# A change to a kernel

A Trainium2 kernel in raw Bass. Each change is traced through the code before it is run; then its result is given, and at the end why.

## The inputs

From the reference program:

~~~python
D_MODEL = 1024
BATCH = 1
SEQ = 128
DEPTH = 2
DEC_BATCH = 1
DEC_SEQ = 512
PAST_LEN = 128
GRID_W = 64
HEAD_DIM = 64
N_HEADS = D_MODEL // HEAD_DIM
H_RET = N_HEADS // 2
H_NA = N_HEADS - H_RET
RET_DK = HEAD_DIM
RET_DV = HEAD_DIM
RET_CHUNK = 128
WIN_R = 8
WIN_C = 16
NA_QB = 16
NA_KBW = NA_QB + WIN_C
NA_NCB = GRID_W // NA_QB
MLA_HEADS = N_HEADS
MLA_Q_LORA = 384
MLA_KV_LORA = 256
MLA_NOPE = 64
MLA_ROPE = 32
MLA_V = 64
MLA_SCALE = (MLA_NOPE + MLA_ROPE) ** -0.5
ROPE_BASE = 10000.0
D_FF = 4 * D_MODEL
Q_BLOCK = 128
N_A_LAYERS = (DEPTH + 1) // 2
N_C_LAYERS = DEPTH // 2
EPS = 1e-6
NEG_INF = -1e30
AC_IN = 2 * H_RET * RET_DK + 2 * H_RET * RET_DV + 3 * H_NA * HEAD_DIM
AC_OUT = H_RET * RET_DV + H_NA * HEAD_DIM
C_IN = MLA_Q_LORA + MLA_KV_LORA + MLA_ROPE
kernel_name = 'hybrid_retention_na_mla_flow_step'
~~~

The reference program's inputs, by name, type and shape:

~~~text
x_prompt: float32 [1, 128, 1024]
x_sample: float32 [1, 512, 1024]
state_ret_fwd: float32 [1, 1, 8, 64, 64]
state_ret_bwd: float32 [1, 1, 8, 64, 64]
cache_na_k: float32 [1, 1, 8, 128, 64]
cache_na_v: float32 [1, 1, 8, 128, 64]
cache_mla_ckv: float32 [1, 1, 128, 256]
cache_mla_kpe: float32 [1, 1, 128, 32]
c: float32 [1, 1024]
c_ctx: float32 [1024]
w_ada: float32 [2, 1024, 6144]
b_ada: float32 [2, 6144]
norm_gains: float32 [2, 4, 1024]
w_mlp_in: float32 [2, 1024, 4096]
w_mlp_out: float32 [2, 4096, 1024]
w_in_ac: float32 [1, 1024, 3584]
w_out_ac: float32 [1, 1024, 1024]
ret_decay_fwd: float32 [1, 8]
ret_decay_bwd: float32 [1, 8]
na_rpb: float32 [1, 8, 15, 31]
w_in_c: float32 [1, 1024, 672]
mla_q_norm: float32 [1, 384]
mla_kv_norm: float32 [1, 256]
w_uq: float32 [1, 384, 1536]
w_uk: float32 [1, 256, 1024]
w_uv: float32 [1, 256, 1024]
w_out_c: float32 [1, 1024, 1024]
~~~

## The kernel

This version passes the check below. Parts that the changes do not touch are left out, as marked.

~~~python
from contextlib import ExitStack
import concourse.bass as bass
from concourse import mybir
F32 = mybir.dt.float32
F32R = mybir.dt.float32r
ALU = mybir.AluOpType
ACT = mybir.ActivationFunctionType
AX = mybir.AxisListType
P = 128
D = 1024
KD = D // P
TL, TC = 512, 128
T = TL + TC
NP = 128
HALF = T // 2
ROWS, GRID_W = 8, 64
BLK = P // ROWS
NB = TL // P
# ... lines 19 to 21 left out
KW = 32
NKEY = KW * ROWS
RPB_R, RPB_C = 15, 31
KQ, KKV = 3, 2
ROPE = 32
DFF = 4096
CH = 8
NCH = DFF // (CH * P)
EPS = 1e-6
MLA_SCALE = 96 ** -0.5
# ... lines 32 to 35 left out
SHIFT1, SCALE1, GATE1, SHIFT2, SCALE2, GATE2 = range(6)
A1, G1, A2, G2 = range(4)
ROW_GAIN, ROW_C, ROW_CTX, ROW_QN, ROW_KVN, VROWS = 0, 64, 72, 80, 83, 85
NORMS = (("in0", KD), ("y0a", KD), ("in0m", KD), ("y0m", KD), ("in1", KD), ("cq", KQ), ("ckv", KKV),
         ("y1a", KD), ("in1m", KD), ("y1m", KD))
STAGES = (("ac", 20, "units", "a"), ("rv", 4, "values", ""), ("nv", 4, "values", ""), ("out0", 8, "sweeps", "a"),
          ("up00", 8, "half0", "a"), ("down00", 8, "half0", "d"), ("up00b", 8, "half1", "a"),
          ("down00b", 8, "half1", "d"), ("up01", 8, "units", "a"),
          ("down01", 8, "units", "d"), ("up02", 8, "units", "a"), ("down02", 8, "units", "d"),
          ("up03", 8, "units", "a"), ("down03", 8, "sweeps", "d"),
          ("in_c", 6, "sweeps", "a"), ("uq", 8, "heads", "ad"), ("uk", 2, "keys", "a"), ("uv", 2, "values", ""),
# ... lines 47 to 51 left out
TILES = {name: n for name, n, _, _ in STAGES}
KIND = {name: kind for name, _, kind, _ in STAGES}
PIECES = tuple((name, 2 * n - 2 if kind == "sweeps" else n) for name, n, kind, _ in STAGES)
UNITS = tuple((name, {"units": n, "half0": n, "half1": n, "sweeps": 2 * n, "heads": 2 * n, "keys": 4 * n, "values": 0}[kind], who)
              for name, n, kind, who in STAGES)
def first_of(table):
    out, at = {}, 0
# ... lines 59 to 66 left out
    for _, n, who in UNITS:
# ... lines 68 to 74 left out
    if KIND[name] in ("half0", "half1"):
# ... lines 76 to 81 left out
def unit_piece(name, u):
    n = TILES[name]
    if KIND[name] == "heads":
        return u // 2
    if KIND[name] == "keys":
        return u // 4
    return u if KIND[name] == "units" or u < n else u - 2
# ... lines 89 to 94 left out
NORM_AT = first_of(NORMS)
NORM_NO = {name: n for n, (name, _) in enumerate(NORMS)}
NORM_K = dict(NORMS)
ADD_AT = {name: sum(k - 2 for _, k in NORMS[:n]) for n, (name, _) in enumerate(NORMS)}
PIECE_AT = first_of(PIECES)
UNIT_AT = first_of(UNITS)
EVAC = evacuations()
ADA = {}
MOD_NO = {"in0": 0, "in0m": 1, "in1": 2, "in1m": 3}
# ... lines 104 to 117 left out
OPS = 2 * KD
IN_C = (3, 4, 5, 0, 1, 2)
GROUPS = tuple((0, j) for j in range(4, 12)) + tuple((1, j) for j in range(12))
# ... lines 121 to 126 left out
RES8, MOD8 = {1: (0, 1), 2: (2, 3), 3: (4, 5), 4: (6, 7)}, {6: (0, 1, 2), 7: (3, 4, 5)}
# ... lines 128 to 131 left out
    n, end = OPS * (G_AC if layer == 0 else G_MLP0), OPS * (G_MLP0 if layer == 0 else G_ALL)
# ... lines 133 to 135 left out
    for at, (name, u) in enumerate(units):
# ... lines 137 to 146 left out
def build(nc, i, o):
    top = ExitStack()
    with top:
        def sem(name):
            return top.enter_context(nc.semaphore(name))
# ... lines 152 to 160 left out
        ps = top.enter_context(nc.psum_tensor("ps", [P, 8, 512], F32))
        def first_bank(g):
            if UNIT_AT["uq"] <= g < UNIT_AT["out1"]:
                return 2 * ((g - UNIT_AT["uq"]) % 3)
            return 2 * (g % 2)
        def pair(g, rows=slice(0, P)):
            b = first_bank(g)
            return ps[rows, b:b + 2, 0:HALF]
        def single(g, rows=slice(0, P)):
            return ps[rows, first_bank(g), 0:HALF]
        def half(s):
            return slice(HALF * s, HALF * (s + 1))
        def two(ap):
            return ap.rearrange("p (n c) -> p n c", n=2)
        xT = sb("xT", [P, KD, T])
# ... lines 176 to 179 left out
        vecT = sb("vecT", [P, VROWS])
        badaT = sb("badaT", [P, 2, 48])
        mod = sb("mod", [P, 2, 48, 2])
        coef = sb("coef", [P, 2, 4, KD, 2])
# ... lines 184 to 190 left out
        nt = sb("nt", [P, 2, T])
# ... lines 192 to 222 left out
        hM_hi, hM_lo, r32, s2, h2_hi, h2_lo, yT = lay(
            0, ("hM_hi", [P, KD, T], F32R), ("hM_lo", [P, KD, T], F32R), ("r32", [P, 2, T], F32), ("s2", [P, 2, T], F32),
            ("h2_hi", [P, CH, T], F32R), ("h2_lo", [P, CH, T], F32R), ("yT", [P, KD, T], F32))
        qm, km, vm, ck_hi, ck_lo, rope, kmas, ckn = lay(
            0, ("qm", [P, NH_MLA, T], F32), ("km", [P, NH_MLA, T + NP], F32), ("vm", [P, 6, D], F32),
            ("ck_hi", [P, KKV, T + NP], F32R), ("ck_lo", [P, KKV, T + NP], F32R), ("rope", [P, T], F32),
            ("kmas", [P, T + NP], F32), ("ckn", [P, KKV, T + NP], F32))
        [cT] = lay(40, ("cT", [P, 6, T], F32))
        pastc, tokc, rt = lay(60, ("pastc", [P, 288], F32), ("tokc", [P, 288], F32), ("rt", [P, 2, T], F32))
        cq_hi, cq_lo = lay(88, ("cq_hi", [P, KQ, T], F32R), ("cq_lo", [P, KQ, T], F32R))
# ... lines 233 to 252 left out
        unit_done, act_evac, dve_evac = sem("unit_done"), sem("act_evac"), sem("dve_evac")
# ... lines 254 to 258 left out
        sq_done, added, sums_done, root_done, rs_ready, rstd_done = [
            [sem(f"{n}{s}") for s in range(2)]
            for n in ("sq_done", "added", "sums_done", "root_done", "rs_ready", "rstd_done")]
        x_done, h_full, h_hi_done, h_lo_done = [
            [sem(f"{n}{s}") for s in range(2)] for n in ("x_done", "h_full", "h_hi_done", "h_lo_done")]
# ... lines 264 to 271 left out
        bias_zero, bm_done, past_t, past_out, nk_t, nk_out, nvs_done = [
            sem(n) for n in ("bias_zero", "bm_done", "past_t", "past_out", "nk_t", "nk_out", "nvs_done")]
        na_s, na_max, na_e, na_p, na_t, na_pt, na_pv, na_out = [
            sem(n) for n in ("na_s", "na_max", "na_e", "na_p", "na_t", "na_pt", "na_pv", "na_out")]
        o_hi_done, o_lo_done = sem("o_hi_done"), sem("o_lo_done")
        h2_hi_done, h2_lo_done = sem("h2_hi_done"), sem("h2_lo_done")
        cn_full, cn_hi, cn_lo = sem("cn_full"), sem("cn_hi"), sem("cn_lo")
# ... lines 279 to 284 stand in the diff
        m_s, m_e, m_pv, m_sum, m_out, sum_a, sum_b = [
            sem(n) for n in ("m_s", "m_e", "m_pv", "m_sum", "m_out", "sum_a", "sum_b")]
        y_t, y_out, y_scaled, y_used, xN_first, xN_done = [
            sem(n) for n in ("y_t", "y_out", "y_scaled", "y_used", "xN_first", "xN_done")]
        class Chain:
            def __init__(self, engine, name):
                self.engine, self.sem, self.n, self.at = engine, sem(name), 0, 0
            def link(self, instruction):
                self.n += 1
                instruction.then_inc(self.sem, 1)
                self.engine.wait_ge(self.sem, self.at + self.n)
# ... lines 296 to 329 left out
            return mats[name][:, :, P * j:P * (j + 1)]
        def sums_at(name, s):
# ... lines 332 to 337 stand in the diff
            for name, k in PIECES:
                if PIECE_AT[name] <= n < PIECE_AT[name] + k:
                    if name == "in_c" and IN_C[piece_tile(name, n - PIECE_AT[name])] == 5:
# ... lines 341 to 343 left out
        def piece_used(n):
            name = [x for x, k in PIECES if PIECE_AT[x] <= n][-1]
            j = n - PIECE_AT[name]
            if name in ("rv", "nv"):
                return v_done, j + 1 + 4 * (name == "nv")
            if name == "uv":
                return vm_done, 6 * (j + 1)
            if name == "uk":
                return unit_done, UNIT_AT["uk"] + 4 * (j + 1)
            if name == "uq":
                return unit_done, UNIT_AT["uq"] + 2 * j + 2
            if KIND[name] == "sweeps" and j >= TILES[name] - 2:
                return unit_done, UNIT_AT[name] + j + 3
            return unit_done, UNIT_AT[name] + j + 1
        def act_split(act, n):
            if n >= PIECE_AT["end"]:
                return
            width = piece_width(n)
            act.wait_ge(w_in[n % STAGE], 16 * (n // STAGE + 1))
            if n >= 2:
                used, count = piece_used(n - 2)
                act.wait_ge(used, count)
            nc.scalar.activation(w_hi[:, n % 2, 0:width], stage[:, n % STAGE, 0:width], ACT.Copy)\
                .then_inc(w_hi_done, 1)
        def dve_split(dve, n):
            if n >= PIECE_AT["end"]:
                return
            width = piece_width(n)
# ... lines 372 to 384 stand in the diff
                .then_inc(ada_in[n % ADA_RING], 16)
# ... lines 386 to 401 left out
        def _(sp):
# ... lines 403 to 528 left out
        def _(pe):
# ... lines 530 to 559 left out
            def sum_squares(name, s):
                at, n, out = NORM_AT[name], NORM_K[name], sums_at(name, s)
                pe.wait_ge(sq_done[s], at + 1)
                if n > 2:
                    pe.wait_ge(added[s], ADD_AT[name] + n - 2)
                for b, tokens in enumerate(blocks(s)):
                    mm(out[:, b:b + 1], rstd[:, tokens], ones[:, 0:1], start=b == 0, stop=False)
                pe.wait_ge(sq_done[s], at + n)
                for b, tokens in enumerate(blocks(s)):
                    last = mm(out[:, b:b + 1], sq[:, (n - 1) % 2, tokens], ones[:, 0:1], start=False, stop=b == 2)
                last.then_inc(sums_done[s], 1)
            def spread_root(name, s):
                no, out = NORM_NO[name], spread(name, s)
                pe.wait_ge(rs_ready[s], no + 1)
                for b, (a, c) in enumerate(((0, 0), (P, 0), (2 * P, HALF - 2 * P))):
                    w = min(P, HALF - a)
                    last = mm(out[:, a:a + w], rs[:, no % 2, 3 * s + b:3 * s + b + 1].to_broadcast([P, P]),
                              ident[:, P - w:P], start=True, stop=True)
                last.then_inc(rstd_done[s], 1)
# ... lines 579 to 833 left out
            def mlp(layer):
                y_name, x_name = f"y{layer}a", f"in{layer}m"
                base = 40 * layer
                for name, c in mlp_stages(layer):
                    s = unit_tile(name, 0)[1] if c == 0 else None
                    for u in range(16 if c == NCH - 1 and name[0] == "d" else 8):
                        at = u + 8 * (name[0] == "d")
                        if name[0] == "u":
                            unit(name, u, KD, P, hM_hi, hM_lo, ready=h_ready(x_name, s) if c == 0 and u == 0 else None,
                                 beside=sums_beside(y_name, x_name, 1, 9, at) if s == 0 else None)
                        else:
                            def ready(k, j):
# ... lines 846 to 857 left out
            def ada_beside(layer, name, u):
                _, steps = ADA[layer]
# ... lines 860 to 866 left out
            def past_keys():
                pe.wait_ge(mla_in, 16 * 3)
                for k in range(KKV):
                    nc.tensor.transpose(ps[:, 6, P * k:P * (k + 1)], pastc[:, P * k:P * (k + 1)], ident[:])
                nc.tensor.transpose(ps[0:ROPE, 7, 0:P], pastc[:, 256:288], ident[:]).then_inc(pc_t, 1)
# ... lines 872 to 882 stand in the diff
                     ready=h_ready("in1", s) if u in (0, 6) else None,
                     beside=beside[u] if u in beside else sums_beside("y0m", "in1", 1, 4, u))
            def latent_sums():
# ... lines 886 to 899 stand in the diff
                        .then_inc(tok_t, 1)
            g0, n0 = UNIT_AT["uk"], PIECE_AT["uk"]
# ... lines 902 to 1078 left out
        def _(act):
# ... lines 1080 to 1089 left out
            def square_root(name, s, features):
                no = NORM_NO[name]
                act.wait_ge(sums_done[s], no + 1)
                if no >= 2:
                    act.wait_ge(rstd_done[s], no - 1)
                f(rs[:, no % 2, 3 * s:3 * s + 3], sums_at(name, s), ACT.Sqrt, scale=1.0 / features, bias=eps[:])\
# ... lines 1096 to 1102 stand in the diff
                square(name, s, u % 8, yT[:, j, half(s)])
            def x_square(name, s, r, k):
                act.wait_ge(x_done[s], KD * r + k + 1)
                square(name, s, k, xT[:, k, half(s)])
            def norm_beside(y_name, x_name, s, r, at, residuals, last, operands):
                if at == 0:
                    square_root(y_name, s, D)
                for k in residuals.get(at, ()):
                    x_square(x_name, s, r, k)
                if at == last:
# ... lines 1113 to 1121 stand in the diff
                if n >= 2:
                    act.wait_ge(mod_t, n - 1)
                f(modrow_a[:, n % 2, :], ps[0:2, n % 2, 0:ADA_W], ACT.Copy).then_inc(modrow_done, 1)
            act.wait_ge(rows_out, 1)
            f(cexp[:], vecT[:, ROW_C:ROW_C + 16], ACT.Exp, scale=-1.0).then_inc(c_exp, 1)
# ... lines 1127 to 1132 left out
            for k in range(KD):
                square("in0", 1, k, xT[:, k, half(1)])
            mod_rows(6)
            square_root("in0", 0, D)
# ... lines 1137 to 1142 stand in the diff
            def row_copy(p, bank):
# ... lines 1144 to 1150 stand in the diff
                last.then_inc(act_evac, 1)
                if j in GATE_AT:
                    m = GATE_AT.index(j)
                    act.wait_ge(act_evac, EVAC[8 + m][0])
# ... lines 1155 to 1159 left out
                if j == 5:
                    act.wait_ge(decay_in, 16 * 3)
                    f(lg[:, 0, :], dec[:], ACT.Exp, scale=LN2).then_inc(decay_exp, 1)
                if j == 8:
                    act.wait_ge(decay_arg, 1)
                    f(lg[:, 2, :], lg[:, 1, :], ACT.Ln).then_inc(decay_exp, 1)
# ... lines 1166 to 1175 stand in the diff
                if h:
                    act.wait_ge(d_used, h)
                f(dmat[:, h % 4, :], dist[:], ACT.Exp, scale=out_lg[:, h:h + 1])
                f(dback[:], dist[:], ACT.Exp, scale=back_lg[:, h:h + 1]).then_inc(d_exp, 1)
# ... lines 1180 to 1248 left out
            def up(name, u, v):
                g, (j, s) = UNIT_AT[name] + u, unit_tile(name, u)
                cols = slice(0, T) if s is None else half(s)
                act.wait_ge(unit_done, g + 1)
                if v >= 2:
                    act.wait_ge(h2_lo_done, v - 1)
                if s is None:
                    f(two(r32[:, v % 2, :]), pair(g), ACT.Relu).then_inc(act_evac, 1)
                else:
                    f(r32[:, v % 2, cols], single(g), ACT.Relu).then_inc(act_evac, 1)
                act.wait_ge(act_evac, EVAC[g][0])
                f(h2_hi[:, j, cols], r32[:, v % 2, cols], ACT.Square).then_inc(h2_hi_done, 1)
# ... lines 1261 to 1268 stand in the diff
                    f(yT[:, j, half(s)], single(g), ACT.Copy).then_inc(act_evac, 1)
            def ada_beside(layer, name, u):
                _, steps = ADA[layer]
                if ("copy", name, u) in steps:
                    row_copy(steps["copy", name, u], 6)
            def mlp(layer):
                y_name, x_name, v = f"y{layer}a", f"in{layer}m", 40 * layer
                for name, c in mlp_stages(layer):
                    early = c == 0 and unit_tile(name, 0)[1] == 0
                    for u in range(16 if c == NCH - 1 and name[0] == "d" else 8):
# ... lines 1279 to 1298 stand in the diff
            def past_copies():
                act.wait_ge(pc_t, 1)
                for k in range(KKV):
                    f(ckn[:, k, TL:TL + NP], ps[:, 6, P * k:P * (k + 1)], ACT.Copy)
                act.wait_ge(km_zero, 3)
                f(kmas[64:96, TL:TL + NP], ps[0:ROPE, 7, 0:P], ACT.Copy).then_inc(pc_out, 1)
            for u in range(12):
                g, (j, s) = UNIT_AT["in_c"] + u, unit_tile("in_c", u)
                j = IN_C[j]
                if u == 0:
                    y_square("y0m", "down03", 15)
                    for k in (6, 7):
                        operand("in1", 0, k, hM_hi)
# ... lines 1312 to 1330 stand in the diff
                if j < KQ:
                    act.wait_ge(act_evac, EVAC[g][0])
                    square("cq", s, (u - 3) % 3, cT[:, j, half(s)])
                elif u >= 10:
                    act.wait_ge(act_evac, EVAC[g][0])
# ... lines 1336 to 1340 left out
            square_root("ckv", 1, KKV * P)
            act.wait_ge(act_evac, EVAC[UNIT_AT["in_c"] + 11][0])
# ... lines 1343 to 1379 stand in the diff
                f(k_hi[e][64:96, 0:TL], turned, ACT.Copy)
                f(k_hi[e][64:96, TL:T], plain, ACT.Copy, scale=0.0)
# ... lines 1382 to 1440 left out
            for p in range(MLA_PAIRS):
                for i in range(10):
# ... lines 1443 to 1449 left out
                    if p and i == 8:
# ... lines 1451 to 1457 stand in the diff
            y_square("y1m", "down13", 15)
            square_root("y1m", 1, D)
            for k in range(KD):
                act.wait_ge(y_t, k + 1)
                src = ps[:, 2 * (k % 2):2 * (k % 2) + 2, :].rearrange("p n c -> p (n c)")[:, 0:T]
                f(ytok[:, :, P * k:P * (k + 1)], src.rearrange("p (b f) -> p b f", b=5), ACT.Copy).then_inc(y_out, 1)
        @block.vector
        def _(dve):
            chain = Chain(dve, "dve_chain")
            link = chain.link
            tt, ts, stt = nc.vector.tensor_tensor, nc.vector.tensor_scalar, nc.vector.scalar_tensor_tensor
            def root(name, s):
                no = NORM_NO[name]
                dve.wait_ge(root_done[s], no + 1)
                nc.vector.reciprocal(rs[:, no % 2, 3 * s:3 * s + 3], rs[:, no % 2, 3 * s:3 * s + 3])\
                    .then_inc(rs_ready[s], 1)
# ... lines 1474 to 1494 stand in the diff
                dve.wait_ge(rstd_done[s], NORM_NO["y1m"] + 1)
# ... lines 1496 to 1499 left out
            def last_tile(k, s, done):
                link(scaled(k, s))
                for out, y, x in result_parts(k, s):
                    last = tt(out, y, x, ALU.add)
                last.then_inc(done, 1)
            def coefficients(layer, part):
                which = {SCALE1: A1, GATE1: G1, SCALE2: A2, GATE2: G2}.get(part)
# ... lines 1507 to 1513 left out
            def mod_columns(c):
                dve.wait_ge(mod_t, c + 1)
                cols = ps[:, 2 + c % 2, 0:4].rearrange("p (j g) -> p j g", g=2)
# ... lines 1517 to 1522 left out
            def mod_pair(p, bank):
                layer, first = GROUPS[2 * p]
                dve.wait_ge(row_t, p + 1)
                cols = ps[:, bank, :].rearrange("p (j c) -> p j c", j=4)
                for h in range(2):
                    at = slice(4 * (first + h), 4 * (first + h) + 4)
# ... lines 1529 to 1576 left out
            root("in0", 0)
            root("in0", 1)
# ... lines 1579 to 1584 stand in the diff
            y, w, ln, z, z2, s, big, out = [lg[:, n, :] for n in range(8)]
            back = lg[:, 0, 0:8]
            def decay_start():
                dve.wait_ge(decay_exp, 1)
                link(ts(w, y, -1.0, 1.0, ALU.mult, ALU.add))
                ts(w, w, 1e-30, None, ALU.max).then_inc(decay_arg, 1)
# ... lines 1591 to 1617 left out
            pair_at = {11: 0, 17: 1}
# ... lines 1619 to 1625 stand in the diff
                    mod_pair(pair_at[n], 6)
# ... lines 1627 to 1634 left out
                if n - 2 in GATE_AT:
                    m = GATE_AT.index(n - 2)
                    dve.wait_ge(g_exp, m + 1)
                    link(ts(nt[:, m % 2, :], nt[:, m % 2, :], 1.0, None, ALU.add))
# ... lines 1639 to 1645 stand in the diff
                link(nc.vector.tensor_reduce(mean, src, AX.X, ALU.add))
                link(ts(mean, mean, -1.0 / HD, None, ALU.mult))
                return tt(dst, src, mean[:, :, None].to_broadcast([P, mean.shape[1], HD]), ALU.add)
            for b in range(5):
                src = ps[:, V_BANKS[b], :]
# ... lines 1651 to 1657 stand in the diff
                link(tt(dmat[:, h % 4, :], dmat[:, h % 4, :], dback[:], ALU.min))
                diagonal = two(dmat[:, h % 4, :])[:, :, 384:512]
                tt(diagonal, diagonal, ident[:, None, :].to_broadcast([P, 2, P]), ALU.add).then_inc(d_used, 1)
# ... lines 1661 to 1717 left out
            def na_rowmin(t, e):
# ... lines 1719 to 1723 left out
                add = bm[:, n % 2, e, :] if b < NB else bm[:, 0, 0, NKEY:NKEY + NP]
# ... lines 1725 to 1744 left out
            for t in range(1, N_NA + 4):
# ... lines 1746 to 1748 left out
                for e in range(2):
                    if t <= N_NA:
# ... lines 1751 to 1763 stand in the diff
                    root(x[0], s)
                for k in tiles.get(at, ()):
                    modulate(*x, s, k)
            def project_out(layer):
# ... lines 1768 to 1777 stand in the diff
                ops, steps = ADA[layer]
                for name, c in mlp_stages(layer):
                    early = c == 0 and unit_tile(name, 0)[1] == 0
                    for u in range(16 if c == NCH - 1 and name[0] == "d" else 8):
                        if early and name[0] == "u" and u == 0:
# ... lines 1783 to 1795 stand in the diff
                            dve.wait_ge(act_evac, EVAC[g][0])
                            link(tt(s2[:, v % 2, cols], r32[:, v % 2, cols], r32[:, v % 2, cols], ALU.mult))
                            v += 1
                            dve.wait_ge(h2_hi_done, v)
# ... lines 1800 to 1812 stand in the diff
                        else:
                            y_, p_ = yT[:, j, half(s)], single(g)
                        if c == 0:
                            nc.vector.tensor_copy(y_, p_).then_inc(dve_evac, 1)
                        else:
                            tt(y_, y_, p_, ALU.add).then_inc(dve_evac, 1)
# ... lines 1819 to 1824 stand in the diff
                        modulate("in1", 1, A1, SHIFT1, 0, k)
# ... lines 1826 to 1855 stand in the diff
                        last = tt(nt[:, k, half(s)], cT[:, KQ + k, half(s)], spread("ckv", s), ALU.mult)
                    link(last)
                    gain = vecT[:, ROW_KVN + k:ROW_KVN + k + 1]
                    ts(ckn[:, k, 0:TL], nt[:, k, 0:TL], gain, None, ALU.mult)
                    ts(ckn[:, k, TL + NP:T + NP], nt[:, k, TL:T], gain, None, ALU.mult).then_inc(cn_full, 1)
                dve.wait_ge(act_evac, EVAC[UNIT_AT["in_c"] + 11][0])
                tt(rt[0:ROPE, 0, 0:TL], cT[0:ROPE, 5, 0:TL], rope[0:ROPE, 0:TL], ALU.mult)
                link(tt(rt[0:ROPE, 1, 0:TL], cT[ROPE:64, 5, 0:TL], rope[ROPE:64, 0:TL], ALU.mult))
                tt(kmas[64:96, 0:TL], rt[0:ROPE, 0, 0:TL], rt[0:ROPE, 1, 0:TL], ALU.add).then_inc(km_rope, 1)
            for h in range(NH_MLA):
# ... lines 1866 to 1884 stand in the diff
                dve.wait_ge(c_s, g + 1)
# ... lines 1886 to 1915 left out
            def inverse(bank, c):
                cols = slice(P * c, P * (c + 1))
# ... lines 1918 to 1930 left out
            for p in range(MLA_PAIRS):
                for i in range(8):
# ... lines 1933 to 1946 left out
                    if p and i == 7:
# ... lines 1948 to 1954 stand in the diff
            for c in range(4):
# ... lines 1956 to 1970 left out
        def _(pool):
            sub = nc.gpsimd.tensor_tensor
# ... lines 1973 to 1986 left out
            def add_square(name, s, k):
# ... lines 1988 to 1991 left out
                    pool.wait_ge(added[s], ADD_AT[name] + k - 1)
# ... lines 1993 to 1999 stand in the diff
                    add_square("in0", s, k)
# ... lines 2001 to 2013 left out
            def bias_window(h, u):
                at = bias[:, h, u:u + 1]
# ... lines 2016 to 2028 left out
            def norm_beside(x_name, s, at, residuals, tiles):
                for k in residuals.get(at, ()):
                    add_square(x_name, s, k)
                for k in tiles.get(at, ()):
                    low_part(x_name, s, k, hM_hi, hM_lo)
            def sweeps(y_name, x_name):
# ... lines 2035 to 2045 left out
            sweeps("y0m", "in1")
# ... lines 2047 to 2053 left out
            nc.gpsimd.memset(rope[96:P, TL:T], 0.0).then_inc(km_zero, 1)
            pool.wait_ge(km_zero, 3)
            for u in range(6):
                norm_beside("in1", 1, u, RES6, MOD6)
            for k in range(3, KD):
# ... lines 2059 to 2071 stand in the diff
            pool.wait_ge(stored, 16 * 6)
            pool.wait_ge(qrope_done, NH_MLA)
# ... lines 2074 to 2127 left out
    part = np.arange(P)
# ... lines 2129 to 2140 left out
        first = int(np.clip(b * BLK - 8, 0, GRID_W - KW))
# ... lines 2142 to 2152 left out
    rope = np.concatenate([cos, sin, cos * MLA_SCALE, sin * MLA_SCALE]).astype(np.float32)
# ... lines 2154 to 2176 left out
~~~

## The check

Each version is built for the chip and then run in the instruction-level simulator with its race detector on. The run must end, and the outputs must be finite and agree with the reference within bounds. A version can fail by a data race, a semaphore race, a deadlock, NaN or inf, wrong values, a read of memory that it has not written, or a refusal by the build. The simulator fills memory that was never written with NaN and refuses most reads of bytes that still belong to an earlier tile.

## Change 1, to the kernel above

~~~diff
--- before.py
+++ after.py
@@ -279,6 +279,7 @@
         pc_t, pc_out, tok_t, tok_out, kmas_done, km_rope, qrope_done, vm_done, vm_out, km_zero = [
             sem(n) for n in ("pc_t", "pc_out", "tok_t", "tok_out", "kmas_done", "km_rope", "qrope_done", "vm_done",
                              "vm_out", "km_zero")]
+        q_plain = sem("q_plain")
         c_s, c_max, c_t, c_row = [sem(n) for n in ("c_s", "c_max", "c_t", "c_row")]
         a_s, a_max, r_t, r_copy, pe_rows, hh_done, qb_nope, qb_pe = [
             sem(n) for n in ("a_s", "a_max", "r_t", "r_copy", "pe_rows", "hh_done", "qb_nope", "qb_pe")]
@@ -332,6 +333,9 @@
             return ps[:, 7 - s, 480:483]
         def spread(name, s):
             return ps[:, 7 - s if name == "ckv" else 4 + s, 0:HALF]
+        def norm_place(name, s, k):
+            n = 2 * (k % 2) + s if name == "in0" else k % 4
+            return nt[:, n // 2, HALF * (n % 2):HALF * (n % 2 + 1)]
         def blocks(s):
             return [slice(HALF * s + a, HALF * s + a + P) for a in (0, P, HALF - P)]
         def piece_width(n):
@@ -372,13 +376,8 @@
             dve.wait_ge(w_hi_done, n + 1)
             nc.vector.tensor_tensor(w_lo[:, n % 2, 0:width], stage[:, n % STAGE, 0:width],
                                     w_hi[:, n % 2, 0:width].bitcast(F32), ALU.subtract).then_inc(w_lo_done, 1)
-        def next_piece(name, u):
-            following = [x for x, _, _, _ in STAGES][[x for x, _, _, _ in STAGES].index(name) + 1:]
-            if u + 1 < dict((x, n) for x, n, _ in UNITS)[name]:
-                n, m = unit_piece(name, u + 1), unit_piece(name, u)
-                new = n >= TILES[name] or KIND[name] != "sweeps" or u + 1 < TILES[name]
-                return PIECE_AT[name] + n if new and n != m else None
-            return PIECE_AT[following[0]] if following else None
+        def split_after(g):
+            return [n + 2 for n in range(PIECE_AT["end"] - 2) if piece_used(n) == (unit_done, g + 1)]
         def load_ada(queue, n):
             src = i["w_ada"][0].rearrange("(k p) m -> p k m", p=P)
             queue.dma_start(ada_a[:, n % ADA_RING], src[:, :, ADA_W * n:ADA_W * (n + 1)])\
@@ -872,11 +871,8 @@
             def query_sums():
                 pe.wait_ge(pc_out, 1)
                 sum_squares("cq", 0)
-            def query_spread():
-                spread_root("cq", 0)
-                spread_root("cq", 1)
-            beside = {6: {0: past_keys}, 8: {0: query_sums}, 9: {4: lambda: sum_squares("cq", 1)},
-                      10: {4: query_spread}}
+            beside = {6: {0: past_keys}, 7: {0: query_sums}, 8: {0: lambda: spread_root("cq", 0)},
+                      9: {4: lambda: sum_squares("cq", 1)}, 10: {0: lambda: spread_root("cq", 1)}}
             for u in range(12):
                 j, s = unit_tile("in_c", u)
                 unit("in_c", u, KD, 64 if IN_C[j] == 5 else P, hM_hi, hM_lo,
@@ -886,14 +882,14 @@
                 sum_squares("ckv", 0)
                 sum_squares("ckv", 1)
             for h in range(NH_MLA):
-                ready = (lambda k, j: pe.wait_ge(cn_lo, k + 1)) if h == 0 else None
+                ready = (lambda k, j: pe.wait_ge(cn_lo, KQ + k + 1)) if h == 0 else None
                 unit("uq", h, KQ, P, cq_hi, cq_lo, ready=ready, base=P * (h % 2), wide=2 * P,
                      beside={2: latent_sums} if h == 0 else None)
                 if h == 1:
                     spread_root("ckv", 0)
                     spread_root("ckv", 1)
                 if h == 6:
-                    pe.wait_ge(cn_lo, KQ + KKV)
+                    pe.wait_ge(cn_lo, 2 * KQ + KKV)
                     for k in range(KKV):
                         nc.tensor.transpose(ps[:, 6, P * k:P * (k + 1)], ckn[:, k, TL + NP:T + NP], ident[:])
                     nc.tensor.transpose(ps[:, 7, 0:ROPE], cT[0:ROPE, 5, TL:T], ident[0:ROPE, 0:ROPE])\
@@ -1096,7 +1092,7 @@
                     .then_inc(root_done[s], 1)
             def operand(name, s, k, out):
                 act.wait_ge(h_full[s], KD * MOD_NO[name] + k + 1)
-                f(out[:, k, half(s)], nt[:, k % 2, half(s)], ACT.Copy).then_inc(h_hi_done[s], 1)
+                f(out[:, k, half(s)], norm_place(name, s, k), ACT.Copy).then_inc(h_hi_done[s], 1)
             def y_square(name, stage, u):
                 j, s = unit_tile(stage, u)
                 act.wait_ge(dve_evac, EVAC[UNIT_AT[stage] + u][1])
@@ -1113,9 +1109,8 @@
                     square_root(x_name, s, D)
                 for k in operands.get(at, ()):
                     operand(x_name, s, k, hM_hi)
-            def split_next(name, u):
-                n = next_piece(name, u)
-                if n is not None:
+            def split(name, u):
+                for n in split_after(UNIT_AT[name] + u):
                     act_split(act, n)
             def mod_rows(n):
                 act.wait_ge(ada_done, n + 1)
@@ -1137,6 +1132,7 @@
             square_root("in0", 1, D)
             mod_rows(7)
             act_split(act, 0)
+            act_split(act, 1)
             for k in range(KD):
                 for s in range(2):
                     operand("in0", s, k, hA_hi)
@@ -1144,7 +1140,7 @@
                 act.wait_ge(ada_red, p + 1)
                 f(ada_rows[p], ps[:, bank, :], ACT.Copy).then_inc(row_out, 1)
             for j in range(20):
-                act_split(act, j + 1)
+                act_split(act, j + 2)
                 act.wait_ge(unit_done, j + 1)
                 dst, scale = ((oT, 1.0), (kT, HD ** -0.5), (gate, 1.0), (oT[:, 4:KD], HD ** -0.5), (kn, 1.0))[j // 4]
                 last = f(two(dst[:, j % 4, 0:T]), pair(j), ACT.Copy, scale=scale)
@@ -1166,10 +1162,9 @@
                 if j == 11:
                     act.wait_ge(decay_arg, 2)
                     f(kdec[:], kdec[:], ACT.Exp).then_inc(decay_exp, 1)
-            for n in range(21, 29):
+            row_copy(2, 1)
+            for n in range(22, 30):
                 act_split(act, n)
-                if n == 21:
-                    row_copy(2, 1)
             def head_decays(h):
                 if h >= 4:
                     act.wait_ge(qe_done, (h - 4) // 2 + 1)
@@ -1261,8 +1256,8 @@
             def project_out(layer):
                 name, y_name, x_name = f"out{layer}", f"y{layer}a", f"in{layer}m"
                 for u in range(16):
-                    split_next(name, u)
                     norm_beside(y_name, x_name, 0, 2 * layer, u - 8, RES8, 5, MOD8)
+                    split(name, u)
                     g, (j, s) = UNIT_AT[name] + u, unit_tile(name, u)
                     act.wait_ge(unit_done, g + 1)
                     square(y_name, s, u % 8, single(g))
@@ -1279,20 +1274,20 @@
                         if early and name[0] == "u" and u == 0:
                             for k in (6, 7):
                                 operand(x_name, 0, k, hM_hi)
-                        split_next(name, u)
                         if early:
                             norm_beside(y_name, x_name, 1, 2 * layer, u + 8 * (name[0] == "d"), RES16, 9, MOD16)
                         ada_beside(layer, name, u)
-                        if name[0] == "u":
-                            up(name, u, v)
-                            v += 1
-                        elif c == NCH - 1:
+                        if c == NCH - 1 and name[0] == "d":
                             if u:
                                 y_square(f"y{layer}m", name, u - 1)
                             if layer == 0:
                                 norm_beside("y0m", "in1", 0, 1, u - 8, RES8, 5, MOD8)
                             elif u == 8:
                                 square_root("y1m", 0, D)
+                        split(name, u)
+                        if name[0] == "u":
+                            up(name, u, v)
+                            v += 1
             head_pair_high(7)
             project_out(0)
             mlp(0)
@@ -1312,19 +1307,20 @@
                 if u == 6:
                     for k in range(3, KD):
                         operand("in1", 1, k, hM_hi)
-                split_next("in_c", u)
                 if u < 6:
                     norm_beside("y0m", "in1", 1, 1, u, RES6, 4, MOD6)
+                if u == 6:
+                    past_copies()
                 if u == 7:
-                    past_copies()
+                    square_root("cq", 0, KQ * P)
+                if u in (9, 11):
+                    s_ = u // 11
+                    for k in range(KQ):
+                        act.wait_ge(cn_full, KQ * s_ + k + 1)
+                        f(cq_hi[:, k, half(s_)], nt[:, k % 2, half(s_)], ACT.Copy).then_inc(cn_hi, 1)
                 if u == 9:
-                    square_root("cq", 0, KQ * P)
-                if u == 10:
                     square_root("cq", 1, KQ * P)
-                if u == 11:
-                    for k in range(KQ):
-                        act.wait_ge(cn_full, k + 1)
-                        f(cq_hi[:, k, :], nt[:, k % 2, :], ACT.Copy).then_inc(cn_hi, 1)
+                split("in_c", u)
                 act.wait_ge(unit_done, g + 1)
                 m = 64 if j == 5 else P
                 f(cT[0:m, j, half(s)], single(g, slice(0, m)), ACT.Copy).then_inc(act_evac, 1)
@@ -1343,37 +1339,33 @@
             f(kmas[64:96, TL + NP:T + NP], cT[0:ROPE, 5, TL:T], ACT.Copy).then_inc(km_rope, 1)
             for h in range(NH_MLA):
                 g = UNIT_AT["uq"] + h
-                if h % 2 == 0:
-                    act_split(act, PIECE_AT["uq"] + h // 2 + 1)
+                split("uq", h)
                 act.wait_ge(unit_done, g + 1)
                 if h == 0:
-                    act.wait_ge(cn_lo, KQ)
-                f(two(qm[0:64, h, :]), pair(g, slice(0, 64)), ACT.Copy, scale=MLA_SCALE)
-                f(two(qm[96:P, h, :]), pair(g, slice(64, 96)), ACT.Copy, scale=MLA_SCALE).then_inc(act_evac, 1)
+                    act.wait_ge(cn_lo, 2 * KQ)
+                f(two(qm[96:P, h, :]), pair(g, slice(64, 96)), ACT.Copy, scale=MLA_SCALE).then_inc(q_plain, 1)
+                f(two(qm[0:64, h, :]), pair(g, slice(0, 64)), ACT.Copy, scale=MLA_SCALE).then_inc(act_evac, 1)
                 if h == 1:
                     act.wait_ge(pc_out, 1)
                     for k in range(KKV):
-                        act.wait_ge(cn_full, KQ + k + 1)
+                        act.wait_ge(cn_full, 2 * KQ + k + 1)
                         f(ck_hi[:, k, :], ckn[:, k, :], ACT.Copy).then_inc(cn_hi, 1)
                 if h == 7:
                     act.wait_ge(tok_t, 1)
                     f(tokc[:, 0:256], ps[:, 6, 0:256], ACT.Copy)
                     f(tokc[:, 256:288], ps[:, 7, 0:ROPE], ACT.Copy).then_inc(tok_out, 1)
-            act_split(act, PIECE_AT["uk"] + 1)
             act.wait_ge(tok_out, 1)
             act.wait_ge(stored, 16 * 6)
             act.wait_ge(qrope_done, NH_MLA)
             act.wait_ge(km_rope, 2)
             for m in range(8):
                 g = UNIT_AT["uk"] + m
-                if m == 4:
-                    act_split(act, PIECE_AT["uv"])
+                split("uk", m)
                 act.wait_ge(unit_done, g + 1)
                 for s in range(2):
                     src = ps[64 * s:64 * s + 64, first_bank(g):first_bank(g) + 2, 0:384]
                     last = f(km[0:64, 2 * m + s, :].rearrange("p (n c) -> p n c", n=2), src, ACT.Copy)
                 last.then_inc(act_evac, 1)
-            act_split(act, PIECE_AT["uv"] + 1)
             def rounded_sides(e):
                 act.wait_ge(vm_done, 6 * (e + 1))
                 plain, turned = km[64:96, 0, TL:T], km[64:96, 0, 0:TL]
@@ -1451,7 +1443,8 @@
                         pair_high(p - 1)
                     if p == MLA_PAIRS - 1 and i == 3:
                         act.wait_ge(r_t, NH_MLA)
-                        act_split(act, PIECE_AT["out1"])
+                        for n in range(2):
+                            act_split(act, PIECE_AT["out1"] + n)
             pair_high(MLA_PAIRS - 1)
             project_out(1)
             mlp(1)
@@ -1474,21 +1467,25 @@
             def residual(name, layer, which, r, s, k):
                 first, cols = KD * r, half(s)
                 dve.wait_ge(rstd_done[s], NORM_NO[name] + 1)
-                if k >= 2:
-                    dve.wait_ge(x_done[s], first + k - 1)
-                link(tt(nt[:, k % 2, cols], yT[:, k, cols], spread(name, s), ALU.mult))
+                if k >= 4:
+                    dve.wait_ge(x_done[s], first + k - 3)
+                place = norm_place(name, s, k)
+                link(tt(place, yT[:, k, cols], spread(name, s), ALU.mult))
                 for a, b, g in HALVES[s]:
-                    last = stt(xT[:, k, a:b], nt[:, k % 2, a:b], coef[:, layer, which, k, g:g + 1],
+                    last = stt(xT[:, k, a:b], place[:, a - HALF * s:b - HALF * s], coef[:, layer, which, k, g:g + 1],
                                xT[:, k, a:b], ALU.mult, ALU.add)
                 last.then_inc(x_done[s], 1)
             def modulate(name, layer, which, shift, s, k):
                 cols = half(s)
                 dve.wait_ge(rstd_done[s], NORM_NO[name] + 1)
-                if k >= 2:
-                    dve.wait_ge(h_lo_done[s], KD * MOD_NO[name] + k - 1)
-                link(tt(nt[:, k % 2, cols], xT[:, k, cols], spread(name, s), ALU.mult))
+                back = 2 if name == "in0" else 4
+                if k >= back:
+                    dve.wait_ge(h_lo_done[s], KD * MOD_NO[name] + k - back + 1)
+                place = norm_place(name, s, k)
+                link(tt(place, xT[:, k, cols], spread(name, s), ALU.mult))
                 for a, b, g in HALVES[s]:
-                    last = ts(nt[:, k % 2, a:b], nt[:, k % 2, a:b], coef[:, layer, which, k, g:g + 1],
+                    part = place[:, a - HALF * s:b - HALF * s]
+                    last = ts(part, part, coef[:, layer, which, k, g:g + 1],
                               mod[:, layer, 8 * shift + k, g:g + 1], ALU.mult, ALU.add)
                 last.then_inc(h_full[s], 1)
             def scaled(k, s):
@@ -1579,6 +1576,7 @@
             mod_columns(6)
             mod_columns(7)
             dve_split(dve, 0)
+            dve_split(dve, 1)
             for k in range(KD):
                 for s in range(2):
                     modulate("in0", 0, A1, SHIFT1, s, k)
@@ -1619,7 +1617,7 @@
             ops_at = {n: (5 * (n - 1), 5) for n in range(1, 20)}
             ops_at[20] = (95, 1)
             for n in range(1, 24):
-                dve_split(dve, n)
+                dve_split(dve, n + 1)
                 if n in ops_at:
                     ada_ops(*ops_at[n])
                 if n in pair_at:
@@ -1639,7 +1637,7 @@
                     link(nc.vector.reciprocal(nt[:, m % 2, :], nt[:, m % 2, :]))
                     tt(gate[:, m, :], gate[:, m, :], nt[:, m % 2, :], ALU.mult).then_inc(g_done, 1)
             mod_pair(2, 1)
-            dve_split(dve, 24)
+            dve_split(dve, 25)
             dve.wait_ge(v_done, 4)
             def centred(dst, src, mean):
                 src, dst = [x.rearrange("p (h d) -> p h d", d=HD) for x in (src, dst)]
@@ -1651,7 +1649,7 @@
                 if b == NB:
                     nc.vector.tensor_copy(rvc[:], src)
                 centred(rv[:, b, :], src, vmean[:, b, :]).then_inc(v_out, 1)
-            for n in range(25, 29):
+            for n in range(26, 30):
                 dve_split(dve, n)
             def smaller_decay(h):
                 dve.wait_ge(d_exp, h + 1)
@@ -1751,13 +1749,14 @@
                         na_norm(t - 1, e)
                 if t >= 4:
                     na_store(t - 4)
-            def split_next(name, u):
-                n = next_piece(name, u)
-                if n is not None:
+            def split(name, u):
+                for n in split_after(UNIT_AT[name] + u):
                     dve_split(dve, n)
             def norm_beside(y, x, s, at, residuals, last, tiles):
                 if at == 0:
                     root(y[0], s)
+                if at == 1 and s:
+                    dve.wait_ge(h_lo_done[0], KD * (MOD_NO[x[0]] + 1))
                 for k in residuals.get(at, ()):
                     residual(*y, s, k)
                 if at == last:
@@ -1768,10 +1767,10 @@
                 name = f"out{layer}"
                 y, x = (f"y{layer}a", layer, G1, 2 * layer), (f"in{layer}m", layer, A2, SHIFT2)
                 for u in range(16):
-                    split_next(name, u)
                     if u == 8:
                         dve.wait_ge(act_evac, EVAC[UNIT_AT[name] + 7][0])
                     norm_beside(y, x, 0, u - 8, RES8, 5, MOD8)
+                    split(name, u)
             def mlp(layer):
                 y, x = (f"y{layer}a", layer, G1, 2 * layer), (f"in{layer}m", layer, A2, SHIFT2)
                 v = 40 * layer
@@ -1783,13 +1782,20 @@
                             for k in (6, 7):
                                 modulate(*x, 0, k)
                             dve.wait_ge(act_evac, EVAC[UNIT_AT[f"out{layer}"] + 15][0])
-                        split_next(name, u)
                         if early:
                             norm_beside(y, x, 1, u + 8 * (name[0] == "d"), RES16, 9, MOD16)
                         if (name, u) in ops:
                             ada_ops(*ops[name, u])
                         if ("columns", name, u) in steps:
                             mod_pair(steps["columns", name, u], 6)
+                        if c == NCH - 1 and layer == 0 and name[0] == "d":
+                            norm_beside(("y0m", 0, G2, 1), ("in1", 1, A1, SHIFT1), 0, u - 8, RES8, 5, MOD8)
+                        elif c == NCH - 1 and name[0] == "d":
+                            if u == 8:
+                                root("y1m", 0)
+                            for k in RES8.get(u - 8, ()):
+                                last_tile(k, 0, xN_first)
+                        split(name, u)
                         g, (j, s) = UNIT_AT[name] + u, unit_tile(name, u)
                         cols = slice(0, T) if s is None else half(s)
                         if name[0] == "u":
@@ -1800,13 +1806,6 @@
                             tt(h2_lo[:, j, cols], s2[:, (v - 1) % 2, cols], h2_hi[:, j, cols].bitcast(F32), ALU.subtract)\
                                 .then_inc(h2_lo_done, 1)
                             continue
-                        if c == NCH - 1 and layer == 0:
-                            norm_beside(("y0m", 0, G2, 1), ("in1", 1, A1, SHIFT1), 0, u - 8, RES8, 5, MOD8)
-                        elif c == NCH - 1:
-                            if u == 8:
-                                root("y1m", 0)
-                            for k in RES8.get(u - 8, ()):
-                                last_tile(k, 0, xN_first)
                         dve.wait_ge(unit_done, g + 1)
                         if s is None:
                             y_, p_ = two(yT[:, j, :]), pair(g)
@@ -1819,6 +1818,17 @@
             dve.wait_ge(stored, 16 * 4)
             project_out(0)
             mlp(0)
+            def query_full(s, k):
+                dve.wait_ge(rstd_done[s], NORM_NO["cq"] + 1)
+                dve.wait_ge(h_lo_done[1], KD * (MOD_NO["in1"] + 1))
+                link(tt(nt[:, k % 2, half(s)], cT[:, k, half(s)], spread("cq", s), ALU.mult))
+                ts(nt[:, k % 2, half(s)], nt[:, k % 2, half(s)], vecT[:, ROW_QN + k:ROW_QN + k + 1], None, ALU.mult)\
+                    .then_inc(cn_full, 1)
+            def query_low(s, k):
+                dve.wait_ge(cn_hi, KQ * s + k + 1)
+                tt(cq_lo[:, k, half(s)], nt[:, k % 2, half(s)], cq_hi[:, k, half(s)].bitcast(F32), ALU.subtract)\
+                    .then_inc(cn_lo, 1)
+                dve.wait_ge(cn_lo, KQ * s + k + 1)
             for u in range(12):
                 if u == 0:
                     for k in (6, 7):
@@ -1826,30 +1836,31 @@
                 if u == 6:
                     for k in range(3, KD):
                         modulate("in1", 1, A1, SHIFT1, 1, k)
-                split_next("in_c", u)
                 if u < 6:
                     norm_beside(("y0m", 0, G2, 1), ("in1", 1, A1, SHIFT1), 1, u, RES6, 4, MOD6)
+                if u == 7:
+                    root("cq", 0)
                 if u == 9:
-                    root("cq", 0)
-                if u == 10:
+                    query_low(0, 0)
+                    query_full(0, 2)
+                    query_low(0, 1)
+                    query_low(0, 2)
                     root("cq", 1)
-            dve.wait_ge(rstd_done[0], NORM_NO["cq"] + 1)
-            dve.wait_ge(rstd_done[1], NORM_NO["cq"] + 1)
-            for k in range(KQ):
-                if k >= 2:
-                    dve.wait_ge(cn_lo, k - 1)
-                for s in range(2):
-                    last = tt(nt[:, k % 2, half(s)], cT[:, k, half(s)], spread("cq", s), ALU.mult)
-                link(last)
-                ts(nt[:, k % 2, :], nt[:, k % 2, :], vecT[:, ROW_QN + k:ROW_QN + k + 1], None, ALU.mult)\
-                    .then_inc(cn_full, 1)
+                if u in (8, 10):
+                    query_full(u // 10, 0)
+                    query_full(u // 10, 1)
+                if u == 11:
+                    query_low(1, 0)
+                    query_full(1, 2)
+                    query_low(1, 1)
+                    query_low(1, 2)
+                split("in_c", u)
             root("ckv", 0)
             root("ckv", 1)
-            dve_split(dve, PIECE_AT["uq"] + 1)
             def key_latents():
                 for s in range(2):
                     dve.wait_ge(rstd_done[s], NORM_NO["ckv"] + 1)
-                dve.wait_ge(cn_lo, KQ)
+                dve.wait_ge(cn_lo, 2 * KQ)
                 dve.wait_ge(pc_out, 1)
                 for k in range(KKV):
                     for s in range(2):
@@ -1866,19 +1877,13 @@
                 g = UNIT_AT["uq"] + h
                 if h == 2:
                     key_latents()
-                if h and h % 2 == 0:
-                    dve_split(dve, PIECE_AT["uq"] + h // 2 + 1)
-                dve.wait_ge(act_evac, EVAC[g][0])
-                if h:
-                    dve.wait_ge(qrope_done, h)
-                for s_, (a, b) in enumerate(((0, HALF), (HALF, T))):
-                    bank = first_bank(g) + s_
-                    tt(rt[64:96, 0, a:b], ps[64:96, bank, 0:b - a], rope[64:96, a:b], ALU.mult)
-                    last = tt(rt[64:96, 1, a:b], ps[96:P, bank, 0:b - a], rope[96:P, a:b], ALU.mult)
-                last.then_inc(dve_evac, 1)
+                split("uq", h)
+                dve.wait_ge(q_plain, h + 1)
+                if h >= 2:
+                    dve.wait_ge(qrope_done, h - 1)
+                tt(two(rt[64:P, h % 2, :]), pair(g, slice(64, P)), two(rope[64:P, :]), ALU.mult).then_inc(dve_evac, 1)
                 dve.wait_ge(dve_evac, EVAC[g][1])
-                tt(qm[64:96, h, :], rt[64:96, 0, :], rt[64:96, 1, :], ALU.add).then_inc(qrope_done, 1)
-            dve_split(dve, PIECE_AT["uk"] + 1)
+                tt(qm[64:96, h, :], rt[64:96, h % 2, :], rt[96:P, h % 2, :], ALU.add).then_inc(qrope_done, 1)
             dve_split(dve, PIECE_AT["uv"])
             dve_split(dve, PIECE_AT["uv"] + 1)
             def context_peaks(g):
@@ -1948,7 +1953,8 @@
                         dve.wait_ge(m_pv, CTX + NKB * p)
                         pair_scaled(p - 1)
                 if p == MLA_PAIRS - 1:
-                    dve_split(dve, PIECE_AT["out1"])
+                    for n in range(2):
+                        dve_split(dve, PIECE_AT["out1"] + n)
             for e in range(2):
                 late_sums(MLA_PAIRS - 1, e)
             dve.wait_ge(m_sum, MLA_PAIRS)
@@ -1993,7 +1999,7 @@
                 sub(rstd[:, half(s)], rstd[:, half(s)], sq[:, k % 2, half(s)], ALU.add).then_inc(added[s], 1)
             def low_part(name, s, k, hi, lo):
                 pool.wait_ge(h_hi_done[s], KD * MOD_NO[name] + k + 1)
-                sub(lo[:, k, half(s)], nt[:, k % 2, half(s)], hi[:, k, half(s)].bitcast(F32), ALU.subtract)\
+                sub(lo[:, k, half(s)], norm_place(name, s, k), hi[:, k, half(s)].bitcast(F32), ALU.subtract)\
                     .then_inc(h_lo_done[s], 1)
             for s in range(2):
                 for k in range(KD):
@@ -2059,13 +2065,10 @@
                 low_part("in1", 1, k, hM_hi, hM_lo)
             for s in range(2):
                 add_square("cq", s, 1)
-            for k in range(KQ):
-                pool.wait_ge(cn_hi, k + 1)
-                sub(cq_lo[:, k, :], nt[:, k % 2, :], cq_hi[:, k, :].bitcast(F32), ALU.subtract).then_inc(cn_lo, 1)
             for k in range(KKV):
-                pool.wait_ge(cn_hi, KQ + k + 1)
+                pool.wait_ge(cn_hi, 2 * KQ + k + 1)
                 sub(ck_lo[:, k, :], ckn[:, k, :], ck_hi[:, k, :].bitcast(F32), ALU.subtract).then_inc(cn_lo, 1)
-            pool.wait_ge(cn_lo, KQ + KKV)
+            pool.wait_ge(cn_lo, 2 * KQ + KKV)
             pool.wait_ge(km_rope, 2)
             pool.wait_ge(pc_out, 1)
             pool.wait_ge(tok_out, 1)
~~~

### Trace

1. The hunks, in order.
   - A new semaphore `q_plain`.
   - `norm_place`: outside `in0`, four half-width slots of `nt` indexed by `k % 4`. For `in0`, slot `2 * (k % 2) + s`.
   - `next_piece` is replaced by `split_after(g)`, driven by `piece_used`.
   - PE: `cq` sums and spreads move to units 7, 8, 9 and 10. `cn_lo` targets become `KQ + k + 1` and `2 * KQ + KKV`.
   - ACT: `operand` reads `norm_place`; `split` comes later in each unit; piece 1 is split early; the 20-unit loop splits `j + 2`; the later range is 22 to 29; `cq_hi` is written per half at u = 9 and 11; `qm` copies are swapped, with `q_plain` on the first.
   - DVE: `residual` and `modulate` use `norm_place` with distance 4; a wait is added at `at == 1 and s`; splits move; `query_full` and `query_low` are new; the query rope becomes one 64-partition multiply and one add.
   - Pool: `low_part` reads `norm_place`; the `cq_lo` loop goes; counts are raised by `KQ`.

2. `norm_place` for `in0`. k=0, s=0 gives n=0: row 0, columns 0 to 319. k=0, s=1 gives n=1: row 0, 320 to 639. k=1 gives row 1. These are the old places `nt[:, k % 2, half(s)]`, and the distance `back = 2` asks for `h_lo_done` of k-2, as before. This part is unchanged in effect.

3. `norm_place` elsewhere. k=0 to 3 gives n=0 to 3, and both s share these bytes. Does half 1 overwrite slots of half 0? Its first `residual` or `modulate` runs under `norm_beside(..., s=1, ...)`, and at step 1 there is `dve.wait_ge(h_lo_done[0], KD * (MOD_NO[x[0]] + 1))`, so all eight half-0 tiles have been read by Pool. RES16 is left out, so whether a residual sits at step 0 cannot be read; `root` at step 0 only writes `rs`. Within a half, k=4 waits for `x_done >= first + 1`, the residual of k=0, and `modulate` waits for `h_lo_done >= KD * MOD_NO + 1`. DVE residuals and modulates share slots too: tile k=0 of `modulate` follows residuals 4 to 7, and `spread` is reached through `rstd_done` of the next norm, whose squares need `x_done` of every k. That closes it.

4. `split_after`. In `ac`, a "units" stage, `piece_used(n)` is `(unit_done, UNIT_AT + j + 1)`, so unit g yields n + 2, whose old slot `n % 2` was freed by unit g. Pieces of value stages use `v_done` or `vm_done` and never match; those successors are issued explicitly. For `uq`, j=0 gives count `UNIT_AT + 2`, so it is released at h=1, 3, and so on. ACT calls `split("uq", h)` before `unit_done` of the same unit, and `act_split` waits for `unit_done` of g+1 itself, which PE reaches only with pieces already split. Each unit's own piece was split two pieces earlier, so PE has what it needs.

5. Boundary of the explicit pieces. `ac` pieces are 0 to 19, `rv` 20 to 23, `nv` 24 to 27, `out0` from 28. ACT splits 0, 1, then 2 to 21, then 22 to 29. DVE splits 0, 1, then n+1 for n=1 to 23 (2 to 24), then 25, then 26 to 29. Both cover 0 to 29 once, and `out0` pieces 0 and 1 (28, 29) are not produced by `split_after`, whose first match there is n=28, giving 30. `uk` has pieces 0 and 1; `split_after` over `uk` gives `uv` 0 and 1 on ACT at m=3 and m=7. DVE issues `uv` 0 and 1 explicitly after its head loop. The counts agree.

6. Query path. PE sums `cq` half 0 at u=7, and ACT roots at u=7, DVE at u=7, PE spreads at u=8, DVE `query_full(0, 0)` and `(0, 1)` at u=8 wait for `rstd_done`. ACT at u=9 waits `cn_full` 1, 2, 3; DVE at u=9 does `query_low(0, 0)` after `cn_hi >= 1`, then `query_full(0, 2)` into `nt` row 0, ordered after it. `cn_full` reaches 3 and `cn_lo` reaches 3 after u=9. At u=11 both reach 6, matching `cn_lo >= KQ + k + 1` on PE and `2 * KQ` elsewhere. `cn_full` for keys starts at 6, matching `2 * KQ + k + 1`. The squares are of u=3 to 5 and 6 to 8 or similar; the unit table is left out, so exact timing of half 1 is not decided here.

7. The `qm` evacuation. ACT copies `pair(g, slice(64, 96))` and raises `q_plain`, then copies `slice(0, 64)`. DVE waits `q_plain >= h + 1` and reads `pair(g, slice(64, P))` while ACT may read partitions 0 to 63 of the same banks. Is this a bank conflict? The Trainium skill's PSUM page counts by bank and 32-partition quadrant: ACT is in quadrants 0 and 1, DVE in 2 and 3, and ACT's quadrant-2 read has finished. It closes. `qm[96:P]` and `qm[0:64]` do not overlap `qm[64:96]`.

8. The new rope operands. The multiply `tt(two(rt[64:P, h % 2, :]), pair(g, slice(64, P)), two(rope[64:P, :]), ALU.mult)` has one PSUM input and one SBUF input, both starting at partition 64, so it is legal. The add is `tt(qm[64:96, h, :], rt[64:96, h % 2, :], rt[96:P, h % 2, :], ALU.add)`. `rt` comes from `lay(60, ...)` as `[P, 2, T]` beside `pastc` and `ckn`, with no space keyword for PSUM, and its F32 tiles alias the other `lay` tiles in SBUF. Both inputs are thus SBUF tensors, one starting at partition 64, the other at 96. Do the two starts have to agree?

9. The old code added `rt[64:96, 0, :]` and `rt[64:96, 1, :]`, both at 64; its shift from 96 to 64 happened in the multiply's output, where `ps[96:P]` and `rope[96:P]` also start alike. The key rope keeps that form: `rt[0:ROPE, 0, 0:TL]` with `rt[0:ROPE, 1, 0:TL]`, and `cT[ROPE:64]` with `rope[ROPE:64]`. The Trainium skill's VectorE page states that the compiler back end compares the start partitions of the SBUF inputs of `tensor_tensor` and refuses the instruction with NCC_IBIR297 when they differ. 64 and 96 differ, for every one of the 16 heads. The instruction is emitted on every build, so nothing at run time can precede the refusal.

10. Weighing. Slot sharing in `norm_place`, the piece counts and the query counters close on the printed lines, with the unit tables unseen. The add with inputs at partitions 64 and 96 is certain and is met while building, before any schedule matters. The forecast is a refusal by the build.

Verdict before the run: the build refuses it (chance of passing: 10 in 100).

### Result

The version passed the check. It also gave the right result on a Trainium2 chip.

## Why change 1 passed

A near version failed with a data race:

~~~text
PsumBankConflict: PSUM bank conflict (core 0): Activation READ(ps) and the earlier DVE READ(ps) both use PSUM bank 0, partitions 64-95, and nothing orders them: the earlier instruction is DVE instruction #1206 and engine Activation is only synchronized with DVE instructions through #1202.
Prior Instruction I-17624 : DVE TensorTensor wait:S[unit_done]>=137 out=[dt.float32@rt_set+81920:[[1280, 64], [1, 640]]] in=[dt.float32@ps_set+262144:[[4096, 64], [512, 2], [1, 320]], dt.float32@rope_set+40960:[[640, 64], [1, 640]]] op=AluOpType.mult  update:S[dve_evac]++1
[cut]
~~~

From that version to this one:

~~~diff
--- before.py
+++ after.py
@@ -280,4 +280,5 @@
             sem(n) for n in ("pc_t", "pc_out", "tok_t", "tok_out", "kmas_done", "km_rope", "qrope_done", "vm_done",
                              "vm_out", "km_zero")]
+        q_plain = sem("q_plain")
         c_s, c_max, c_t, c_row = [sem(n) for n in ("c_s", "c_max", "c_t", "c_row")]
         a_s, a_max, r_t, r_copy, pe_rows, hh_done, qb_nope, qb_pe = [
@@ -1343,6 +1344,6 @@
                 if h == 0:
                     act.wait_ge(cn_lo, 2 * KQ)
-                f(two(qm[0:64, h, :]), pair(g, slice(0, 64)), ACT.Copy, scale=MLA_SCALE)
-                f(two(qm[96:P, h, :]), pair(g, slice(64, 96)), ACT.Copy, scale=MLA_SCALE).then_inc(act_evac, 1)
+                f(two(qm[96:P, h, :]), pair(g, slice(64, 96)), ACT.Copy, scale=MLA_SCALE).then_inc(q_plain, 1)
+                f(two(qm[0:64, h, :]), pair(g, slice(0, 64)), ACT.Copy, scale=MLA_SCALE).then_inc(act_evac, 1)
                 if h == 1:
                     act.wait_ge(pc_out, 1)
@@ -1878,5 +1879,5 @@
                     key_latents()
                 split("uq", h)
-                dve.wait_ge(unit_done, g + 1)
+                dve.wait_ge(q_plain, h + 1)
                 if h >= 2:
                     dve.wait_ge(qrope_done, h - 1)
~~~

The tightest place is the query evacuation, where ScalarE and VectorE both read the PSUM banks of one head. The DVE multiply now reads `pair(g, slice(64, P))`, and ACT reads `pair(g, slice(64, 96))`, so both touch partitions 64-95.

The rule is on the PSUM skill page: two engines on one bank and one 32-partition quadrant collide, reads against reads included. The simulator enforces it in the message.

The near version let DVE start on `unit_done`. The message names that multiply (I-17624, `wait:S[unit_done]>=137`, input from partition 64 over 64 partitions) and an unordered Activation read of bank 0, partitions 64-95. The second instruction is not printed; the `qm[96:P]` copy is the likely one, since its source is those partitions.

Here that copy comes first and raises `q_plain`, and DVE waits `dve.wait_ge(q_plain, h + 1)`. The remaining ACT copy reads `slice(0, 64)`, quadrants 0 and 1, while DVE reads quadrants 2 and 3.

The following add has SBUF inputs at partitions 64 and 96. By the VectorE page's model it does not hang here: a following split starts in quadrant 0 and is held, the next multiply has a single SBUF input, and the next add is held by its input at 96. The chip run gave the right result.

The trace in hindsight. Step 9 went wrong. It took `tt(qm[64:96, h, :], rt[64:96, h % 2, :], rt[96:P, h % 2, :], ALU.add)` as certain to be refused with NCC_IBIR297. The VectorE page does state that refusal for `tensor_tensor`, but this version was built and ran, so page and result disagree for this build path. No printed line shows why the check did not fire. Step 10 and the verdict repeat the error: step 10 calls the refusal certain.

The step assumed that the check stands in the path of this build. The same page gives a hang model for exactly such an instruction, and no step ran it. Tracing it through the next split, multiply and add would have shown that the add causes no hang by that model, though not that the build would accept it.

Step 8 placed `rt` beside `ckn`; its `lay(60, ...)` holds `pastc`, `tokc` and `rt`. Step 7 closed the real PSUM risk by the right rule. The fault that step 9 named is in the passing version and did no harm.

To carry over. When two engines evacuate overlapping partitions of a PSUM bank, compare their reads by bank and 32-partition quadrant, and find the wait that covers the overlapping read, as here the one on the semaphore raised by that read itself. For a VectorE add whose SBUF inputs start in different quadrants, also trace the page's hang model and do not rest the forecast on the back end's refusal alone.
